# A change to a kernel

A Trainium2 kernel in raw Bass. Each change is traced through the code before it is run; then its result is given, and at the end why.

## The inputs

From the reference program:

~~~python
D_MODEL = 2048
BATCH = 1
SEQ = 256
DEPTH = 2
HEAD_DIM = 128
ATTN_WIDTH = D_MODEL // 2
N_HEADS_A = ATTN_WIDTH // HEAD_DIM
IDX_HEADS = 16
IDX_DIM = 64
INDEX_TOPK = 256
Q_BLOCK = 128
REL_BUCKETS = 32
REL_MAX_DIST = 128
CONV_CH = D_MODEL // 2
CONV_WIDTH = 31
POOL_WINDOWS = (2, 4, 8, 16)
POOL_GROUPS = len(POOL_WINDOWS)
POOL_CH = D_MODEL // POOL_GROUPS
N_GROUPS = 4
EXPERTS_PER_GROUP = 4
N_EXPERTS = N_GROUPS * EXPERTS_PER_GROUP
EXPERT_FF = D_MODEL // 4
INNER_TOPK = 2
IN_SPLITS = (ATTN_WIDTH, HEAD_DIM, HEAD_DIM, IDX_HEADS * IDX_DIM, IDX_DIM, IDX_HEADS, 2 * CONV_CH)
IN_WIDTH = sum(IN_SPLITS)
MIX_WIDTH = ATTN_WIDTH + CONV_CH
N_EVEN = (DEPTH + 1) // 2
N_ODD = DEPTH // 2
NORM_EPS = 1e-6
kernel_name = "dsa_conformer_pool_hmoe_hybrid"
_drawn_inputs = setup_inputs
def setup_inputs(seed: int = 0) -> dict:
    key = jax.random.key(seed)
    ks = jax.random.split(key, 24)
    def nrm(k, shape, scale):
        return jax.random.normal(k, shape, jnp.float32) * scale
    def gain(k, shape):
        return 1.0 + 0.05 * jax.random.normal(k, shape, jnp.float32)
    return {
        "x": nrm(ks[0], (BATCH, SEQ, D_MODEL), 1.0),
        "rel_bias": nrm(ks[1], (REL_BUCKETS, N_HEADS_A), 0.5),
        "mix_norm_e": gain(ks[2], (N_EVEN, D_MODEL)),
        "w_in_e": nrm(ks[3], (N_EVEN, D_MODEL, IN_WIDTH), D_MODEL ** -0.5),
        "q_norm_e": gain(ks[4], (N_EVEN, HEAD_DIM)),
        "k_norm_e": gain(ks[5], (N_EVEN, HEAD_DIM)),
        "conv_w_e": nrm(ks[6], (N_EVEN, CONV_WIDTH, CONV_CH), CONV_WIDTH ** -0.5),
        "conv_b_e": nrm(ks[7], (N_EVEN, CONV_CH), 0.02),
        "conv_ln_g_e": gain(ks[8], (N_EVEN, CONV_CH)),
        "conv_ln_b_e": nrm(ks[9], (N_EVEN, CONV_CH), 0.02),
        "w_out_e": nrm(ks[10], (N_EVEN, MIX_WIDTH, D_MODEL), MIX_WIDTH ** -0.5),
        "mix_norm_o": gain(ks[11], (N_ODD, D_MODEL)),
        "pool_w_o": nrm(ks[12], (N_ODD, POOL_GROUPS, POOL_CH, POOL_CH), POOL_CH ** -0.5),
        "pool_scale_o": gain(ks[13], (N_ODD, D_MODEL)),
        "ffn_norm": gain(ks[14], (DEPTH, D_MODEL)),
        "router_group_w": nrm(ks[15], (DEPTH, D_MODEL, N_GROUPS), D_MODEL ** -0.5),
        "router_group_b": nrm(ks[16], (DEPTH, N_GROUPS), 0.01),
        "router_expert_w": nrm(ks[17], (DEPTH, D_MODEL, N_EXPERTS), D_MODEL ** -0.5),
        "router_expert_b": nrm(ks[18], (DEPTH, N_EXPERTS), 0.01),
        "w_gate": nrm(ks[19], (DEPTH, N_EXPERTS, D_MODEL, EXPERT_FF), D_MODEL ** -0.5),
        "w_up": nrm(ks[20], (DEPTH, N_EXPERTS, D_MODEL, EXPERT_FF), D_MODEL ** -0.5),
        "w_down": nrm(ks[21], (DEPTH, N_EXPERTS, EXPERT_FF, D_MODEL), EXPERT_FF ** -0.5),
    }
def setup_inputs(seed=0):
    import zlib
    import numpy as np
    out = dict(_drawn_inputs(seed))
    spreads = {}
    factors = {'q_norm_e': 2.822,
     'k_norm_e': 2.755,
     'conv_ln_b_e': 3.107,
     'router_group_b': 3.613,
     'router_expert_b': 4.706}
    for name, (base, spread) in spreads.items():
        noise = np.random.default_rng([zlib.crc32(name.encode()), seed]).standard_normal(out[name].shape)
        drawn = base * np.exp(spread * noise) if base else spread * noise
        out[name] = __import__('jax').numpy.asarray(drawn.astype(out[name].dtype))
    for name, factor in factors.items():
        out[name] = (out[name] * factor).astype(out[name].dtype)
    return out
~~~

## The kernel

This version passes the check below. Parts that the changes do not touch are left out, as marked.

~~~python
from contextlib import ExitStack
import numpy as np
import concourse.bass as bass
from concourse import mybir
ALU = mybir.AluOpType
ACT = mybir.ActivationFunctionType
F32 = mybir.dt.float32
I32 = mybir.dt.int32
F32R = mybir.dt.float32r
X = mybir.AxisListType.X
P = 128
D = 2048
SEQ = 256
NT = SEQ // P
KC = D // P
HEADS, HD = 8, 128
# ... lines 17 to 36 left out
KVW = 256
IKW = 80
RING = 8
BLK = 4 * 512
HALF = BLK // 2
# ... lines 42 to 44 left out
UNITS = [(0, "g"), (0, "u"), (1, "g"), (0, "d"), (1, "u"), (2, "g"), (1, "d"), (2, "u"), (3, "g"), (2, "d"),
# ... lines 46 to 54 left out
def mixer0_jobs():
# ... lines 56 to 58 left out
    jobs += [("a1", (0, 1)), ("g1", (4, 5)), ("q0", (2, 3)), ("q1", (0, 1))]
# ... lines 60 to 62 left out
    jobs += [(f"oT{i}", (4 + i,)) for i in range(4)]
    jobs += [("wa0", (2, 3)), ("wa1", (0, 1)), ("wa2", (4, 5)), ("wa3", (6, 7)), ("mean", (2,)), ("var", (3,)), ("rstd", (2,))]
    jobs += [("wc0", (0, 1)), ("wc1", (4, 5)), ("wc2", (6, 7)), ("wc3", (0, 1))]
    return jobs
JOBS = mixer0_jobs()
# ... lines 68 to 77 stand in the diff
def indexer_heads(i):
    if i < 4:
        return 0, [8 * (i // 2) + 2 * m + i % 2 for m in range(4)]
    i -= 4
    return 1, [4 * (i // 2) + 2 * m + i % 2 for m in range(2)]
def build(nc, a):
    x_in, out = a["x"], a["out"]
    ctx = ExitStack()
    with ctx:
        def sb(name, shape, dt=F32):
            return ctx.enter_context(nc.sbuf_tensor(name, shape, dt))
        def sem(name):
            return ctx.enter_context(nc.semaphore(name))
        x_sb = sb("x_sb", [P, NT, D])
        xn = sb("xn", [P, NT * D])
        split_hi = sb("split_hi", [P, SPLITS, HALF], F32R)
        split_lo = sb("split_lo", [P, SPLITS, HALF], F32R)
        cat = sb("cat", [P, 4 * D], F32R)
        ring = sb("ring", [P, RING, BLK])
# ... lines 97 to 110 left out
        before = const_sb[:, P:2 * P]
# ... lines 112 to 126 left out
        STAGES = 3
        GAIN_AT = CC * (PAD + SEQ) + CC * SEQ
        gain, _ = cut(GAIN_AT, D)
# ... lines 130 to 143 left out
        hsq, o = cut(o, NT, HEADS)
        hms, o = cut(o, NT, HEADS)
        hrs, o = cut(o, NT, HEADS)
        smax, o = cut(o, NT, HEADS)
        ssum, o = cut(o, NT, HEADS)
        srec, o = cut(o, NT, HEADS)
        bias_sb = xn[:, NT * HEADS * HD:].rearrange("p (h s) -> p h s", h=HEADS)
        logits0 = il_relu.rearrange("p a b -> p (a b)").rearrange("p (h s) -> p h s", h=HEADS)
# ... lines 152 to 159 left out
        qn = xn[:, 0:NT * HEADS * HD].rearrange("p (t c) -> p t c", t=NT)
        qT = iqT
        pT0 = qn.rearrange("p t c -> p (t c)")[:, 0:HEADS * P]
        pT1 = iqT.rearrange("p a b -> p (a b)").rearrange("p (s c) -> p s c", s=2)
        def cat_cut(at, a, b):
# ... lines 165 to 171 stand in the diff
        y = [cat[:, (2 + i) * D:(3 + i) * D] for i in range(2)]
        scale_bc = gain
        next_gain, o2 = cut(0, D)
        mixed, o2 = cut(o2, 2, 512)
        band, _ = cut(GAIN_AT + D + STAGES * 512, NT, 4 * SEQ)
        hT32, _ = cut(0, KC, SEQ)
        stage, end = cut(GAIN_AT + D, STAGES, 512)
# ... lines 179 to 203 left out
        rel_sb = conv.rearrange("p a b -> p (a b)")[0:BUCKETS, 1024:1024 + HEADS]
        bias_row = conv.rearrange("p a b -> p (a b)")[0:HEADS, 1536:2048]
        npass_i = sb("npass_i", [P, 4], I32)
        ps = ctx.enter_context(nc.psum_tensor("ps", [P, 8, 512], F32))
# ... lines 208 to 253 left out
        oT_out = sem("oT_out")
        attn_lo = sem("attn_lo")
# ... lines 256 to 264 left out
        mixer_in = [sem(f"mixer_in{s}") for s in range(RING)]
        mixer_hi = sem("mixer_hi")
        mixer_lo = sem("mixer_lo")
        mixer_used = sem("mixer_used")
        pool_hi = sem("pool_hi")
        pool_lo = sem("pool_lo")
        normed_hi = sem("normed_hi")
        conv_hi = sem("conv_hi")
# ... lines 273 to 278 stand in the diff
        pooled_hi = sem("pooled_hi")
        pool_in = [sem(f"pool_in{s}") for s in range(NG)]
        moe = []
        for l in range(2):
            moe.append({n: sem(f"{n}_{l}") for n in (
# ... lines 284 to 287 left out
            moe[l]["in"] = [sem(f"moe_in{l}_{s}") for s in range(RING)]
# ... lines 289 to 293 left out
        def kvi_block(kq):
            def parts(slot):
                out = []
                for h in range(2):
                    rows = slice(4 * kq + 2 * h, 4 * kq + 2 * h + 2)
                    both = ring[:, slot, h * HALF:h * HALF + 2 * (KVW + IKW)].rearrange("p (k n) -> p k n", k=2)
                    out.append((both[:, :, 0:KVW], w_in[:, rows, K0:K0 + KVW]))
                    out.append((both[:, :, KVW:KVW + IKW], w_in[:, rows, IK0:IK0 + IKW]))
# ... lines 302 to 309 left out
        DIRECT0 = len(mixer_blocks)
        for half in (0, 2):
            mixer_blocks += [out_block(half + q, n) for n in range(4) for q in range(2)]
        NMIX = len(mixer_blocks)
        MOE0 = [NMIX, NMIX + ROUND + NG]
        POOL0 = NMIX + ROUND
# ... lines 316 to 321 stand in the diff
            e, kind = UNITS[j // 4]
            name, rows = {"g": ("w_gate", KC), "u": ("w_up", KC), "d": ("w_down", FC)}[kind]
            w = a[name][l].rearrange("e (p k) n -> p e (k n)", k=rows)
            return w[:, bass.ds(g * EPG + e, 1), (j % 4) * BLK:(j % 4 + 1) * BLK]
        def unit_done(eng, l, p, e, kind):
            eng.wait_ge(moe[l]["used"], p * (2 * PASS_BLOCKS) + (8 * (UNITS.index((e, kind)) + 1) + SPLITS))
        def moe_slot(l, j):
            return (MOE0[l] + j) % RING
# ... lines 330 to 335 stand in the diff
        for i in range(12):
            heads_before.append(heads_before[-1] + len(indexer_heads(i)[1]))
        def emptied(name):
            kind, i = name.rstrip("0123456789"), int(name[-1] if name[-1].isdigit() else 0)
            if name in ("il10", "il11"):
                i = int(name[2:])
            return {"a": (u_done, i + 1), "g": (th_done, i + 1), "flip": (bias_out, i + 1), "kvi": (k_scaled, 2), "iq": (iq_out, i + 1),
# ... lines 343 to 349 stand in the diff
                    .then_inc(router_in, 16)
                eng.dma_start(router_b[:, cols], a[f"router_{name}_b"][l:l + 1, :].partition_broadcast(P)) \
                    .then_inc(router_in, 16)
        block = ctx.enter_context(nc.Block())
        @block.sync
        def _(sp):
            for t in range(NT):
                sp.dma_start(x_sb[:, t, :], x_in[0, t * P:(t + 1) * P, :]).then_inc(x_loaded[t], 16)
            sp.dma_start(gain, a["mix_norm_e"].partition_broadcast(P)).then_inc(gain_in, 16)
            def small_loads():
                for dst, name in ((rel_sb, "rel_bias"), (one_hot, "one_hot")):
                    sp.dma_start(dst, a[name]).then_inc(rows_in, 16)
                row = lambda name, n: a[name][0].rearrange("(c p) -> c p", p=P)
                for at, src, n in ((V_CB, row("conv_b_e", CC), CC), (V_LG, row("conv_ln_g_e", CC), CC),
                                   (V_LB, row("conv_ln_b_e", CC), CC), (V_QN, a["q_norm_e"], 1),
                                   (V_KN, a["k_norm_e"], 1)):
                    sp.dma_start(vec_rows[at:at + n, 0, :], src).then_inc(rows_in, 16)
                taps = a["conv_w_e"][0].rearrange("w (c p) -> (w c) p", p=P)
                for h in range(2):
                    sp.dma_start(vec_rows[0:CW_HALF, 1 + h, :], taps[h * CW_HALF:(h + 1) * CW_HALF, :]).then_inc(rows_in, 16)
                load_router(sp, 0)
            for b, parts in enumerate(mixer_blocks):
                s = b % RING
# ... lines 373 to 379 stand in the diff
                sp.dma_start(ring[:, moe_slot(l, j):moe_slot(l, j) + 1, :], moe_source(l, g, j)) \
                    .then_inc(moe[l]["in"][moe_slot(l, j)], 16)
            def stream_round(l, base):
                split = moe[l]["lo"]
                with sp.Fori(0, NG - 1) as g:
                    for j in range(RING, PASS_BLOCKS):
                        sp.wait_ge(split, g * (2 * PASS_BLOCKS) + 2 * (base + j - RING + 1))
                        if UNITS[j // 4] == (0, "d") and j % 4 == 0:
                            sp.sem_inc(down_started, 1)
                        load_moe(l, g, j)
                    for j in range(RING):
                        sp.wait_ge(split, g * (2 * PASS_BLOCKS) + 2 * (base + PASS_BLOCKS + j - RING + 1))
                        load_moe(l, g + 1, j)
                for j in range(RING, PASS_BLOCKS):
                    sp.wait_ge(split, 2 * ((NG - 1) * PASS_BLOCKS + base + j - RING + 1))
                    load_moe(l, NG - 1, j)
            for l in range(2):
# ... lines 397 to 403 stand in the diff
                        sp.wait_ge(pool_lo, 2 * (owner - POOL0 + 1))
                    load_moe(l, 0, j)
                stream_round(l, 0)
                sp.wait_ge(moe[l]["route_done"], 1)
                more = sp.value_load(npass_i[0:1, 2 * l + 1:2 * l + 2], min_val=0, max_val=NG)
                with sp.If(more > 0):
                    for j in range(RING):
                        sp.wait_ge(moe[l]["lo"], 2 * (ROUND + j - RING + 1))
                        load_moe(l, 0, j)
                    stream_round(l, ROUND)
                if l == 0:
                    splits_more = more * (2 * PASS_BLOCKS)
                    for g in range(NG):
                        sp.wait_ge(moe[0]["lo"], splits_more + 2 * (ROUND - RING + g + 1))
                        sp.dma_start(ring[:, (POOL0 + g) % RING, :].rearrange("p (k n) -> p k n", k=4),
                                     a["pool_w_o"][0, g].rearrange("(k p) n -> p k n", p=P)) \
                            .then_inc(pool_in[g], 16)
                else:
                    for i in range(8):
                        t, b = i // 4, i % 4
                        sp.wait_ge(moe[1]["x_moved"], more * 8 + (8 * (NG - 1) + i + 2))
                        cols = slice(b * 512, (b + 1) * 512)
                        sp.dma_start(out[0, t * P:(t + 1) * P, cols], x_sb[:, t, cols]).then_inc(x_stored, 16)
            sp.wait_ge(x_stored, 16 * 8)
        @block.gpsimd
        def _(pool):
            def root(i):
                pool.wait_ge(sum_done, i + 1)
                nc.gpsimd.tensor_scalar(meansq[:, i], sumsq[:, i], 1.0 / D, EPS, ALU.mult, ALU.add) \
# ... lines 433 to 436 left out
            def head_root(n, dst, tmp, src, width):
                nc.gpsimd.tensor_scalar(tmp, src, 1.0 / HD, EPS, ALU.mult, ALU.add).then_inc(head_ms, 1)
# ... lines 439 to 444 left out
            for i in range(2):
                for t in range(NT):
                    pool.wait_ge(hsq_done, NT * i + t + 1)
                    heads = slice(4 * i, 4 * i + 4)
# ... lines 449 to 467 left out
        def _(act):
            def copy(out, in_, scale=1.0):
                return nc.scalar.activation(out, in_, ACT.Copy, scale=scale)
            act.dma_start(const_sb[:], a["const"]).then_inc(ident_in, 16)
            def norm(i, blocks):
                for t, b, signal, count in blocks:
                    act.wait_ge(signal, count)
                    nc.scalar.activation(xn[:, t * D + b * 512:t * D + (b + 1) * 512], x_sb[:, t, b * 512:(b + 1) * 512],
# ... lines 476 to 479 left out
            norm(0, [(t, b, x_loaded[t], 16) for t in range(NT) for b in range(4)])
            def wait_job(name):
                wait_for_job(act, name)
# ... lines 483 to 489 stand in the diff
                        act.wait_ge(mixer_used, u - SPLITS + 1)
                    copy(split_hi[:, u % SPLITS, 0:n], raw_half(b % RING, u % 2, n)).then_inc(mixer_hi, 1)
                at[0] = end
            def split_past(name, more):
                split_to(STREAM_END[name] + more)
            for q in range(8):
                t, kq = q // 4, q % 4
                act.wait_ge(xT_done, q + 1)
                copy(hT[0][:, 4 * kq:4 * kq + 4, t * P:(t + 1) * P],
                     ps[:, q, :].rearrange("p (k s) -> p k s", k=4)).then_inc(normed_hi, 1)
            def gate_tanh(i):
# ... lines 501 to 503 left out
                first = BANKS[f"g{i}"][0]
# ... lines 505 to 508 left out
            copy(vec_sb[:, 0:V_LG], ps[:, 2, 0:V_LG])
            copy(vec_sb[:, V_LG:V_QN], ps[:, 2, V_LG:V_QN], 0.5)
            copy(vec_sb[:, V_QN:V_ROWS], ps[:, 2, V_QN:V_ROWS])
            copy(cw_sb[:], ps[:, 2, 64:64 + CW_ROWS], 0.5).then_inc(vec_out, 1)
            act.wait_ge(vec_done, 2)
            copy(bias_row, ps[0:HEADS, 3, :]).then_inc(vec_out, 1)
            act.wait_ge(vec_out, 2)
            act.dma_start(bias_dram, bias_row).then_inc(bias_stored, 16)
            split_past("a0", 4)
            act.wait_ge(bias_stored, 16)
            act.dma_start(bias_up, bass.AP(tensor=bias_dram.tensor, offset=0,
                                           ap=[[1, P], [512, HEADS], [1, SEQ]])).then_inc(bias_loaded, 16)
            split_past("g0", 3)
            gate_tanh(0)
            def flipped_out(i):
                wait_job(f"flip{i}")
                copy(bias_sb[:, 4 * i:4 * i + 4, :].rearrange("p h s -> p (h s)"),
# ... lines 526 to 533 left out
            for h in range(2):
                copy(ik2[:, :, h * ID:(h + 1) * ID], ps[:, 6:8, KVW:KVW + ID])
            copy(iw_sb, ps[:, 6:8, KVW + ID:KVW + IKW], IH ** -0.5 * ID ** -0.5).then_inc(kvi_out, 1)
# ... lines 537 to 540 left out
            split_past("kvi", 7)
            wait_job("kT")
            copy(kT, ps[:, 0, 0:SEQ], vec_sb[:, V_KN:V_KN + 1])
            copy(ikT, ps[:, 0, SEQ:2 * SEQ]).then_inc(kT_out, 1)
            def iq_copy(i):
                wait_job(f"iq{i}")
                first = BANKS[f"iq{i}"][0]
                copy(iqT[:, 4 * i:4 * i + 4, :].rearrange("p c s -> p (c s)"),
                     ps[:, first:first + 2, :].rearrange("p b n -> p (b n)")).then_inc(iq_out, 1)
            split_past("iq0", 2)
            iq_copy(0)
            split_past("iq1", 2)
            iq_copy(1)
            for i in range(12):
                split_past("iq1", 4 + i)
# ... lines 556 to 558 left out
                nc.scalar.activation(il_relu[:, i % 2, :], ps[:, BANKS[f"il{i}"][0], :], ACT.Relu).then_inc(relu_done, 1)
            split_past("g1", 3)
            gate_tanh(1)
            def q_squares(i):
                wait_job(f"q{i}")
                for t in range(NT):
                    nc.scalar.activation(qn[:, t, 512 * i:512 * i + 512], ps[:, BANKS[f"q{i}"][t], :], ACT.Square).then_inc(qsq_done, 1)
            def q_out(i):
                t, hq = i // 2, i % 2
                wait_job(f"qT{i}")
                copy(qT[:, 4 * hq:4 * hq + 4, t * P:(t + 1) * P],
                     ps[:, BANKS[f"qT{i}"][0], :].rearrange("p (h s) -> p h s", h=4),
# ... lines 571 to 577 stand in the diff
            for t, lg in enumerate((logits0, bias_sb)):
                act.wait_ge(logit_step, 5 + 3 * t)
                for h in range(HEADS):
# ... lines 581 to 583 left out
            for t, lg in enumerate((logits0, bias_sb)):
                act.wait_ge(prob_step, t + 1)
                for h in range(HEADS):
                    last = copy(lg[:, h, :], lg[:, h, :], srec[:, t, h:h + 1])
                last.then_inc(prob_done, 1)
            for i in range(6):
                wait_job(f"pT{i}")
                dst = pT0[:, i * 512:(i + 1) * 512] if i < 2 else pT1[:, (i - 2) // 2, (i % 2) * 512:(i % 2) * 512 + 512]
                copy(dst, ps[:, BANKS[f"pT{i}"][0], :]).then_inc(pT_out, 1)
            split_past("q1", 4)
# ... lines 594 to 607 stand in the diff
            for j in range(4):
                act.wait_ge(ln_step, 5 + j)
                for c in (2 * j, 2 * j + 1):
# ... lines 611 to 620 left out
            split_to(STREAM_END["wc3"])
            def moe_act(l):
# ... lines 623 to 629 left out
                for q in range(0, 8, 2):
                    t, kq = q // 4, q % 4
                    act.wait_ge(xT_done, 8 * (1 + l) + q + 1)
                    copy(hT32[:, 4 * kq:4 * kq + 4, t * P:(t + 1) * P], ps[:, q, :].rearrange("p (k s) -> p k s", k=4)) \
                        .then_inc(xT_out, 1)
                def split(p, first, last):
                    for u in range(first, last):
                        if u % 2 == 0:
                            act.wait_ge(m["in"][moe_slot(l, u // 2)],
                                        p * (16 * PASS_BLOCKS // RING) + 16 * (u // 2 // RING + 1))
                        act.wait_ge(m["used"], p * (2 * PASS_BLOCKS) + (u + 1))
                        copy(split_hi[:, u % SPLITS, :], raw_half(moe_slot(l, u // 2), u % 2)).then_inc(m["hi"], 1)
# ... lines 642 to 657 left out
                def y_hi():
                    for b in range(4):
                        copy(y[0][:, b * 512:(b + 1) * 512], ps[:, BANK_Y + b, :]).then_inc(m["y_hi"], 1)
                def one_pass(p, first_pass=False):
                    def turned(e):
                        act.wait_ge(m["actT_done"], p * EPG + (e + 1))
                        copy(actT[0], ps[:, BANK_T, :].rearrange("p (k s) -> p k s", k=FC)).then_inc(m["actT_hi"], 1)
# ... lines 665 to 671 left out
                    for u in range(4, 19):
                        split(p, u, u + 1)
                        if not first_pass and u - 3 in SCATTER_AT:
# ... lines 675 to 680 left out
                            copy(stage[:, i % STAGES, :], ps[:, BANK_Y + i % 4, :]).then_inc(m["staged"], 1)
# ... lines 682 to 685 left out
                    copy(comb_slot, ps[:, BANK_T, NT * P:NT * P + EPG]).then_inc(m["misc_out"], 1)
# ... lines 687 to 714 left out
            for u in range(2 * NG):
                if u == SPLITS:
                    for i in range(8):
                        act.wait_ge(dT_done, i + 1)
                        copy(dT[0][:, 2 * i:2 * i + 2, :], ps[:, i, :].rearrange("p (c s) -> p c s", c=2)).then_inc(pooled_hi, 1)
# ... lines 720 to 723 left out
                copy(split_hi[:, u % SPLITS, :], raw_half((POOL0 + u // 2) % RING, u % 2)).then_inc(pool_hi, 1)
            moe_act(1)
        @block.vector
        def _(dve):
# ... lines 728 to 736 left out
            def norm(i, permuted):
# ... lines 738 to 744 left out
                for n in range(4):
                    t, h = (n // 2, n % 2) if permuted else (n % 2, n // 2)
                    dst, src, by = xn[:, t * D:(t + 1) * D], x_sb[:, t, :], next_gain if i == 3 else gain
                    if permuted:
                        half = slice(8 * h, 8 * h + 8)
                        dst = dst.rearrange("p (k j) -> p k j", k=KC)[:, half, :]
                        src, by = [z.rearrange("p (j k) -> p k j", k=KC)[:, half, :] for z in (src, by)]
                    else:
                        half = slice(h * D // 2, (h + 1) * D // 2)
                        dst, src, by = dst[:, half], src[:, half], by[:, half]
                    stt(out=dst, in0=src, scalar=rstd[:, i, t:t + 1], in1=by, op0=ALU.mult, op1=ALU.mult).then_inc(xn_done, 1)
            def low(dst, full, hi):
                return tt(dst, full, hi.bitcast(F32), ALU.subtract)
            def split_channels():
                for q in range(8):
                    t, kq = q // 4, q % 4
                    at = (slice(None), slice(4 * kq, 4 * kq + 4), slice(t * P, (t + 1) * P))
                    dve.wait_ge(normed_hi, q + 1)
                    low(hT[1][at], ps[:, q, :].rearrange("p (k s) -> p k s", k=4), hT[0][at]).then_inc(xT_out, 1)
# ... lines 764 to 776 left out
            def convolve(more):
                end = min(at[1] + more, taps_open[0])
                for n in range(at[1], end):
                    c, w = conv_ops[n]
                    tap = cw_sb[:, w * CC + c:w * CC + c + 1]
                    if w == 0:
                        ts(conv[:, c, :], uT[:, c, 0:SEQ], tap, vec_sb[:, V_CB + c:V_CB + c + 1], ALU.mult, ALU.add) \
                            .then_inc(conv_step, 1)
                    else:
                        dve.wait_ge(conv_step, n - 1)
                        stt(out=conv[:, c, :], in0=uT[:, c, w:w + SEQ], scalar=tap, in1=conv[:, c, :],
                            op0=ALU.mult, op1=ALU.add).then_inc(conv_step, 1)
# ... lines 789 to 795 stand in the diff
                    convolve(taps)
                at[0] = end
            def split_past(name, more, taps=0):
                split_to(STREAM_END[name] + more, taps)
            def gated_input(i):
                wait_job(f"a{i}")
                dve.wait_ge(th_done, i + 1)
                first = BANKS[f"a{i}"][0]
# ... lines 804 to 808 left out
            def normalise_q(i):
# ... lines 810 to 814 left out
                convolve(2)
                for t in range(NT):
                    dve.wait_ge(head_rs, 2 + NT * i + t)
                    r = hrs[:, t, 4 * i:4 * i + 4].unsqueeze(2).to_broadcast([P, 4, HD])
                    tt(qn[:, t, 512 * i:512 * i + 512].rearrange("p (h d) -> p h d", h=4),
                       ps[:, BANKS[f"q{i}"][t], :].rearrange("p (h d) -> p h d", h=4), r, ALU.mult).then_inc(qn_done, 1)
            nc.vector.memset(uT[:, :, 0:PAD], 0.0)
            split_past("g0", 3)
            dve.wait_ge(vec_out, 1)
            gated_input(0)
            split_past("kvi", 3, 2)
# ... lines 826 to 848 left out
            for r in range(TOPK // 8):
                split_past("g1", r)
                if r == 4:
                    gated_input(1)
                for t in range(NT):
                    S = (t + 1) * P
                    src = picked if r else score
                    if r:
                        dve.wait_ge(topk_step, n - 2)
                    nc.vector.max(top8[:, t, :], src[:, t, 0:S]).then_inc(topk_step, 1)
                    n += 1
                    dve.wait_ge(topk_step, n)
                    nc.vector.match_replace(picked[:, t, 0:S], top8[:, t, :], src[:, t, 0:S], TAKEN).then_inc(topk_step, 1)
                    n += 1
            split_past("q0", 0)
# ... lines 864 to 872 left out
            split_past("q0", 1)
            dve.wait_ge(topk_step, n + 4)
            dve.wait_ge(bias_out, 2)
            for t, (dst, src) in enumerate(((logits0, bias_sb[:, :, P:SEQ]), (bias_sb, bias_sb))):
                S = (t + 1) * P
                tt(dst, src, picked[:, t, 0:S].unsqueeze(1).to_broadcast([P, HEADS, S]), ALU.add).then_inc(logit_step, 1)
                dve.wait_ge(logit_step, t + 1)
            split_past("q0", 3)
# ... lines 881 to 887 stand in the diff
                wait_job(f"lg{t}")
                first, end = BANKS[f"lg{t}"][0], BANKS[f"lg{t}"][-1] + 1
                src = ps[:, first:end, :].rearrange("p b n -> p (b n)")
                stt(out=flat, in0=src, scalar=HD ** -0.5, in1=flat, op0=ALU.mult, op1=ALU.add).then_inc(logit_step, 1)
# ... lines 892 to 894 left out
                ts(smax[:, t, :], hms[:, t, :], -1.0, None, ALU.mult).then_inc(logit_step, 1)
            for t in range(NT):
                convolve(8)
# ... lines 898 to 910 stand in the diff
            def add_job(name):
                wait_job(name)
# ... lines 913 to 921 stand in the diff
            dve.wait_ge(ln_step, 1)
# ... lines 923 to 929 stand in the diff
            for t in range(NT):
                ts(rstd_diag[:, t, :], ident, rstd_conv[:, t:t + 1], None, ALU.mult).then_inc(diag_done, 1)
            add_job("wa3")
            def scale_conv(j):
# ... lines 934 to 936 left out
                tt(two, two, ps[:, BANKS["rstd"][0], 0:SEQ].unsqueeze(1).to_broadcast([P, 2, SEQ]), ALU.mult).then_inc(ln_step, 1)
# ... lines 938 to 942 left out
            def lo_of_conv(j):
                dve.wait_ge(conv_hi, j + 1)
                two = slice(2 * j, 2 * j + 2)
                low(convT[1][:, two, :], conv[:, two, :], convT[0][:, two, :]).then_inc(conv_lo, 1)
# ... lines 947 to 958 left out
            for n in range(4):
                split_past(f"wc{n}", min(2, 4 * (3 - n)))
                if n == 0:
                    dve.wait_ge(x_added, 8)
                add_job(f"wc{n}")
            def moe_dve(l):
# ... lines 965 to 989 left out
                src = ps[:, 2, 0:64].rearrange("p (t c) -> p t c", t=NT)[:, :, 0:20]
# ... lines 991 to 1044 left out
                def slots_lo(p, q):
                    dve.wait_ge(m["slots_hi"], p * 4 + (q + 1))
                    part = (slice(None), slice(4 * q, 4 * q + 4))
                    low(hgT[1][part], ps[:, GATHER_BANK[q], :].rearrange("p (k s) -> p k s", k=4), hgT[0][part]) \
                        .then_inc(m["gather_out"], 1)
                def y_lo(p, b):
                    dve.wait_ge(m["y_hi"], p * 4 + (b + 1))
                    cols = slice(b * 512, (b + 1) * 512)
                    low(y[1][:, cols], ps[:, BANK_Y + b, :], y[0][:, cols]).then_inc(m["y_lo"], 1)
# ... lines 1054 to 1060 left out
                def one_pass(p, first_pass=False):
# ... lines 1062 to 1073 left out
                    def turned_lo(e):
                        dve.wait_ge(m["actT_hi"], p * EPG + (e + 1))
                        low(actT[1], ps[:, BANK_T, :].rearrange("p (k s) -> p k s", k=FC), actT[0]).then_inc(m["actT_out"], 1)
# ... lines 1077 to 1143 left out
        def _(pe):
            mm = nc.tensor.matmul
# ... lines 1146 to 1149 left out
            def turn_vectors():
# ... lines 1151 to 1155 left out
                mm(ps[0:HEADS, 3, :], rel_sb, one_hot, start=True, stop=True).then_inc(vec_done, 1)
# ... lines 1157 to 1165 left out
            def start_job(name):
                for b in BANKS[name]:
                    if (owner := owner_before(name, b)) is not None:
                        signal, count = emptied(owner)
                        pe.wait_ge(signal, count)
# ... lines 1171 to 1179 left out
            def next_unit(k, n, off=0):
                pe.wait_ge(mixer_lo, stream[0] + 1)
# ... lines 1182 to 1186 left out
            def channels_job(name, between=lambda q: None):
                start_job(name)
                for q in range(8):
                    between(q)
                    w = next_unit(2, 512)
                    for k in range(2):
                        first, end = q == 0 and k == 0, q == 7 and k == 1
                        for c in range(4):
                            last = product(ps[:, BANKS[name][c // 2], (c % 2) * SEQ:(c % 2 + 1) * SEQ],
                                           pick_parts(w, ALL, k, slice(c * P, (c + 1) * P)), pick_parts(hT, ALL, 2 * q + k),
                                           first and c % 2 == 0, end, skip_group_check=True)
                    last.then_inc(mixer_used, 1)
            def tokens_job(name, between=lambda q: None):
                start_job(name)
                for q in range(8):
                    between(q)
                    w = next_unit(2, 512)
                    for k in range(2):
                        for t, b in enumerate(BANKS[name]):
                            last = product(ps[:, b, :], pick_parts(hT, ALL, 2 * q + k, slice(t * P, (t + 1) * P)),
                                           pick_parts(w, ALL, k), q == 0 and k == 0, q == 7 and k == 1)
                    last.then_inc(mixer_used, 1)
            def kvi_job(between):
                start_job("kvi")
                for q in range(8):
                    between(q)
                    w = next_unit(2, KVW + IKW)
                    for k in range(2):
                        for t, b in enumerate(BANKS["kvi"]):
                            last = product(ps[:, b, 0:KVW + IKW], pick_parts(hT, ALL, 2 * q + k, slice(t * P, (t + 1) * P)),
                                           pick_parts(w, ALL, k), q == 0 and k == 0, q == 7 and k == 1)
                    last.then_inc(mixer_used, 1)
            def out_job(name, parts, between=lambda q: None):
                start_job(name)
                for q in range(4):
                    between(q)
                    w = next_unit(2, 512)
                    for k in range(2):
                        for t, b in enumerate(BANKS[name]):
# ... lines 1226 to 1231 stand in the diff
                for t in range(NT):
                    turn(ps[:, 0, t * P:(t + 1) * P], k_sb[:, t, :])
                for t in range(NT):
                    last = turn(ps[:, 0, SEQ + t * P:SEQ + (t + 1) * P], ik2[:, t, :])
                last.then_inc(job_done, 1)
            def flip_bias(i):
# ... lines 1238 to 1240 left out
                for c in range(2):
                    heads = slice(4 * i + 2 * c, 4 * i + 2 * c + 2)
                    last = mm(ps[:, 2 + c, :], upside, bias_up[:, heads, :].rearrange("p h s -> p (h s)"), start=True, stop=True)
                last.then_inc(job_done, 1)
            def indexer(i):
# ... lines 1246 to 1248 left out
                for m, h in enumerate(heads):
                    rows = slice((h % 2) * ID, (h % 2 + 1) * ID)
                    last = mm(ps[:, BANKS[f"il{i}"][0], m * S:(m + 1) * S], iqT[rows, h // 2, t * P:(t + 1) * P],
                              ikT[rows, 0:S], start=True, stop=True)
                last.then_inc(job_done, 1)
            def turn_q(i):
                start_job(f"qT{i}")
                t, hq = i // 2, i % 2
                pe.wait_ge(qn_done, 2 * hq + t + 1)
                for h in range(4):
                    last = turn(ps[:, BANKS[f"qT{i}"][0], h * P:(h + 1) * P], qn[:, t, (4 * hq + h) * HD:(4 * hq + h + 1) * HD])
                last.then_inc(job_done, 1)
            def logits(t):
# ... lines 1262 to 1265 left out
                for h in range(HEADS):
# ... lines 1267 to 1269 left out
            def turn_probs(i):
                start_job(f"pT{i}")
                t, st, hq = (0, 0, i) if i < 2 else (1, (i - 2) // 2, i % 2)
# ... lines 1273 to 1277 left out
            def attend(i):
                start_job(f"oT{i}")
                t, hq = i // 2, i % 2
# ... lines 1281 to 1319 left out
            def beside_wa3(q):
# ... lines 1321 to 1332 left out
            tokens_job("q1")
            for i in range(4):
                turn_q(i)
            for t in range(NT):
                logits(t)
            for i in range(6):
# ... lines 1339 to 1348 stand in the diff
                pe.wait_ge(squared, h + 1)
                squares_sum(h)
            start_job("rstd")
            pe.wait_ge(diag_done, NT)
            for t in range(NT):
                last = mm(ps[:, BANKS["rstd"][0], t * P:(t + 1) * P], ones[:], rstd_diag[:, t, :], start=True, stop=True)
            last.then_inc(job_done, 1)
            out_job("wc0", convT, lambda q: pe.wait_ge(conv_lo, q + 1))
            for n in range(1, 4):
                out_job(f"wc{n}", convT)
            def moe_pe(l):
# ... lines 1360 to 1363 left out
                for t in range(NT):
                    for k in range(KC):
                        last = mm(ps[:, 2, 32 * t:32 * t + 20], hT32[:, k, t * P:(t + 1) * P], router_w[:, k, :],
# ... lines 1367 to 1369 left out
                mm(ps[:, BANK_T, 0:NG], before, oneh[:, 0, :], start=True, stop=True)
                mm(ps[:, BANK_T, 8:8 + NG], ones[:], oneh[:, 0, :], start=True, stop=False)
                mm(ps[:, BANK_T, 8:8 + NG], before, oneh[:, 1, :], start=False, stop=True)
                mm(ps[:, BANK_T, 16:16 + NG], ones[:], oneh[:, 0, :], start=True, stop=False)
                mm(ps[:, BANK_T, 16:16 + NG], ones[:], oneh[:, 1, :], start=False, stop=True).then_inc(m["rank_done"], 1)
                def gather(p, quads=range(4)):
                    pe.wait_ge(m["pick_ready"], p + 1)
                    for q in quads:
                        if q >= 2:
                            pe.wait_ge(m["gather_out"], p * 4 + (q - 1))
                        for k in range(4 * q, 4 * q + 4):
                            for t in range(NT):
                                last = mm(ps[:, GATHER_BANK[q], (k % 4) * P:(k % 4 + 1) * P],
                                          xn[:, t * D + k * P:t * D + (k + 1) * P], pick[:, t, :],
# ... lines 1384 to 1463 left out
            for c in range(KC):
                if c % 8 == 0:
                    pe.wait_ge(xn_done, 4 * 2 + 2 * (c // 8) + 2)
                bank, off, g = c // 2, (c % 2) * SEQ, c // 4
# ... lines 1468 to 1487 left out
    before = (i[:, None] < i[None, :]).astype(np.float32)
# ... lines 1489 to 1518 left out
~~~

## The check

Each version is built for the chip and then run in the instruction-level simulator with its race detector on. The run must end, and the outputs must be finite and agree with the reference within bounds. A version can fail by a data race, a semaphore race, a deadlock, NaN or inf, wrong values, a read of memory that it has not written, or a refusal by the build. The simulator fills memory that was never written with NaN and refuses most reads of bytes that still belong to an earlier tile.

## Change 1, to the kernel above

~~~diff
--- before.py
+++ after.py
@@ -68,10 +68,11 @@
 JOB_AT = {name: i for i, (name, _) in enumerate(JOBS)}
 BANKS = dict(JOBS)
 STREAM = [(name, 8) for name in ("a0", "g0", "kvi", "iq0", "iq1", "a1", "g1", "q0", "q1")]
-STREAM += [(f"wa{n}", 4) for n in range(4)] + [(f"wc{n}", 4) for n in range(4)]
+STREAM += [(f"wc{n}", 4) for n in range(4)]
+DIRECT = [f"wa{n}" for n in range(4)]
 STREAM_END = {name: sum(k for _, k in STREAM[:i + 1]) for i, (name, _) in enumerate(STREAM)}
 def job_number(name):
-    return sum(n not in STREAM_END for n, _ in JOBS[:JOB_AT[name] + 1])
+    return sum(n not in STREAM_END and n not in DIRECT for n, _ in JOBS[:JOB_AT[name] + 1])
 def owner_before(name, bank):
     before = [n for n, banks in JOBS[:JOB_AT[name]] if bank in banks]
     return before[-1] if before else None
@@ -165,7 +166,7 @@
             return [cat[:, at + i * a * b:at + (i + 1) * a * b].rearrange("p (a b) -> p a b", b=b) for i in range(2)]
         hT = cat_cut(0, KC, SEQ)
         convT = cat_cut(0, CC, SEQ)
-        attnT = cat_cut(2 * D, HEADS, SEQ)
+        attnT = xn[:, NT * HEADS * HD:].rearrange("p (h s) -> p h s", h=HEADS)
         dT = cat_cut(0, KC, SEQ)
         hgT = cat_cut(0, KC, P)
         actT = cat_cut(2 * D, FC, P)
@@ -273,6 +274,7 @@
         conv_lo = sem("conv_lo")
         ident_in = sem("ident_in")
         gain_in = sem("gain_in")
+        direct_used = sem("direct_used")
         diag_done = sem("diag_done")
         gained = sem("gained")
         squared = sem("squared")
@@ -316,6 +318,14 @@
         kvi_at = range(8, 12)
         def mixer_landed(b):
             return 16 * sum(4 if c in kvi_at else 1 for c in range(b % RING, b + 1, RING))
+        DIRECT_BLOCKS = range(DIRECT0, DIRECT0 + 8)
+        def split_block(u):
+            return u // 2 if u // 2 < DIRECT0 else u // 2 + len(DIRECT_BLOCKS)
+        def wait_block_free(eng, b):
+            if b in DIRECT_BLOCKS:
+                eng.wait_ge(direct_used, b - DIRECT0 + 1)
+            else:
+                eng.wait_ge(mixer_lo, 2 * (b + 1 - (len(DIRECT_BLOCKS) if b > DIRECT0 else 0)))
         def raw_half(slot, half, n=HALF):
             return ring[:, slot, half * HALF:half * HALF + n]
         def moe_source(l, g, j):
@@ -330,6 +340,8 @@
         def wait_for_job(eng, name):
             if name in STREAM_END:
                 eng.wait_ge(mixer_used, STREAM_END[name])
+            elif name in DIRECT:
+                eng.wait_ge(direct_used, 2 * DIRECT.index(name) + 2)
             else:
                 eng.wait_ge(job_done, job_number(name))
         heads_before = [0]
@@ -343,7 +355,7 @@
                     "kT": (kT_out, 1), "il": (relu_done, i + 1), "q": (qn_done, 2 * i + 2), "qT": (qT_out, i + 1),
                     "lg": (logit_step, 3 + 3 * i), "mean": (ln_step, 1), "var": (ln_step, 4), "rstd": (ln_step, 8),
                     "wa": (x_added, 2 * i + 2), "wc": (x_added, 2 * i + 10), "pT": (pT_out, i + 1),
-                    "oT": (attn_lo, i + 1)}[kind]
+                    "oT": (oT_out, i + 1)}[kind]
         def load_router(eng, l):
             for cols, name in ((slice(0, NG), "group"), (slice(NG, 20), "expert")):
                 eng.dma_start(router_w[:, :, cols], a[f"router_{name}_w"][l].rearrange("(p k) g -> p k g", k=KC)) \
@@ -373,7 +385,7 @@
                 if b == RING // 2:
                     small_loads()
                 if b >= RING:
-                    sp.wait_ge(mixer_lo, 2 * (b - RING + 1))
+                    wait_block_free(sp, b - RING)
                 for dst, src in parts(s):
                     sp.dma_start(dst, src).then_inc(mixer_in[s], 16)
             def load_moe(l, g, j):
@@ -397,7 +409,7 @@
                 for j in range(RING):
                     owner = MOE0[l] + j - RING
                     if l == 0:
-                        sp.wait_ge(mixer_lo, 2 * (owner + 1))
+                        wait_block_free(sp, owner)
                     elif owner < POOL0:
                         sp.wait_ge(moe[0]["lo"], splits_more + 2 * (owner - MOE0[0] + 1))
                     else:
@@ -483,7 +495,7 @@
             at = [0]
             def split_to(end):
                 for u in range(at[0], end):
-                    b, n = u // 2, 2 * (KVW + IKW) if u // 2 in kvi_at else HALF
+                    b, n = split_block(u), 2 * (KVW + IKW) if u // 2 in kvi_at else HALF
                     if u % 2 == 0:
                         act.wait_ge(mixer_in[b % RING], mixer_landed(b))
                     if u >= SPLITS:
@@ -571,7 +583,7 @@
                      vec_sb[:, V_QN:V_QN + 1]).then_inc(qT_out, 1)
             split_past("q0", 2)
             q_squares(0)
-            split_past("q1", 2)
+            split_past("q1", 0)
             q_squares(1)
             for i in range(4):
                 q_out(i)
@@ -594,14 +606,12 @@
             for i in range(4):
                 t, hq = i // 2, i % 2
                 wait_job(f"oT{i}")
-                copy(attnT[0][:, 4 * hq:4 * hq + 4, t * P:(t + 1) * P],
+                copy(attnT[:, 4 * hq:4 * hq + 4, t * P:(t + 1) * P],
                      ps[:, BANKS[f"oT{i}"][0], :].rearrange("p (h s) -> p h s", h=4)).then_inc(oT_out, 1)
-            split_past("wa3", 0)
             for h in range(2):
                 act.wait_ge(ln_step, 2 + h)
                 half = slice(4 * h, 4 * h + 4)
                 nc.scalar.activation(vsq[:, half, :], conv[:, half, :], ACT.Square).then_inc(squared, 1)
-            split_past("wa3", 4)
             def hi_of_conv(j):
                 act.wait_ge(conv_done, j + 1)
                 copy(convT[0][:, 2 * j:2 * j + 2, :], conv[:, 2 * j:2 * j + 2, :]).then_inc(conv_hi, 1)
@@ -789,7 +799,7 @@
                 at[1] = end
             def split_to(end, taps=0):
                 for u in range(at[0], end):
-                    b, n = u // 2, 2 * (KVW + IKW) if u // 2 in kvi_at else HALF
+                    b, n = split_block(u), 2 * (KVW + IKW) if u // 2 in kvi_at else HALF
                     dve.wait_ge(mixer_hi, u + 1)
                     low(split_lo[:, u % SPLITS, 0:n], raw_half(b % RING, u % 2, n), split_hi[:, u % SPLITS, 0:n]) \
                         .then_inc(mixer_lo, 1)
@@ -881,7 +891,6 @@
             normalise_q(0)
             split_past("q1", 0, 3)
             normalise_q(1)
-            split_past("q1", 2, 2)
             flat0 = logits0.rearrange("p h s -> p (h s)")
             flat1 = bias_sb.rearrange("p h s -> p (h s)")
             for t, (flat, lg) in enumerate(((flat0, logits0), (flat1, bias_sb))):
@@ -898,13 +907,6 @@
                 dve.wait_ge(exp_done, t + 1)
                 nc.vector.reciprocal(srec[:, t, :], ssum[:, t, :]).then_inc(prob_step, 1)
             convolve(20)
-            split_past("q1", 4, 2)
-            for i in range(4):
-                t, hq = i // 2, i % 2
-                part = (slice(None), slice(4 * hq, 4 * hq + 4), slice(t * P, (t + 1) * P))
-                dve.wait_ge(oT_out, i + 1)
-                low(attnT[1][part], ps[:, BANKS[f"oT{i}"][0], :].rearrange("p (h s) -> p h s", h=4), attnT[0][part]) \
-                    .then_inc(attn_lo, 1)
             def add_x(n, t, bank):
                 cols = x_sb[:, t, n * 512:(n + 1) * 512]
                 tt(cols, ps[:, bank, :], cols, ALU.add).then_inc(x_added, 1)
@@ -913,9 +915,8 @@
                 for t, bank in enumerate(BANKS[name]):
                     add_x(int(name[-1]), t, bank)
             for n in range(3):
-                split_past(f"wa{n}", 2, 6)
+                convolve(36)
                 add_job(f"wa{n}")
-            split_past("wa3", 0, 6)
             convolve(CONV_TAPS)
             wait_job("mean")
             ts(mean_sb, ps[:, BANKS["mean"][0], 0:SEQ], 1.0 / CCH, None, ALU.mult).then_inc(ln_step, 1)
@@ -923,7 +924,6 @@
             for h in range(2):
                 half = conv[:, 4 * h:4 * h + 4, :]
                 tt(half, half, mean_sb.unsqueeze(1).to_broadcast([P, 4, SEQ]), ALU.subtract).then_inc(ln_step, 1)
-            split_past("wa3", 4)
             wait_job("var")
             ts(rvar, ps[:, BANKS["var"][0], 0:NT], 1.0 / CCH, EPS, ALU.mult, ALU.add).then_inc(ln_step, 1)
             dve.wait_ge(ln_pool, 1)
@@ -1226,6 +1226,20 @@
                             last = product(ps[:, b, :], pick_parts(parts, ALL, 2 * q + k, slice(t * P, (t + 1) * P)),
                                            pick_parts(w, ALL, k), q == 0 and k == 0, q == 3 and k == 1)
                     last.then_inc(mixer_used, 1)
+            def direct_job(name, src, between=lambda q: None):
+                start_job(name)
+                for q in range(4):
+                    between(q)
+                    b = DIRECT0 + 2 * int(name[-1]) + q // 2
+                    if q % 2 == 0:
+                        pe.wait_ge(mixer_in[b % RING], mixer_landed(b))
+                    w = raw_half(b % RING, q % 2).rearrange("p (k n) -> p k n", k=2)
+                    for k in range(2):
+                        for t, bank in enumerate(BANKS[name]):
+                            last = mm(ps[:, bank, :], src[:, 2 * q + k, t * P:(t + 1) * P], w[:, k, :],
+                                      start=q == 0 and k == 0, stop=q == 3 and k == 1)
+                    if q % 2:
+                        last.then_inc(direct_used, 1)
             def turn_k():
                 start_job("kT")
                 pe.wait_ge(k_scaled, 2)
@@ -1339,10 +1353,10 @@
                 turn_probs(i)
             for i in range(4):
                 attend(i)
-            pe.wait_ge(attn_lo, 4)
+            pe.wait_ge(oT_out, 4)
             for n in range(3):
-                out_job(f"wa{n}", attnT)
-            out_job("wa3", attnT, beside_wa3)
+                direct_job(f"wa{n}", attnT)
+            direct_job("wa3", attnT, beside_wa3)
             pe.wait_ge(conv_step, CONV_TAPS)
             channel_sum("mean", conv, 1)
             for h in range(2):
~~~

### Trace

1. The hunks, in order.
- `STREAM` loses `wa0..wa3`. `DIRECT` names them, and `job_number` excludes them.
- `attnT` moves from a hi/lo pair in `cat` to one F32 view, `xn[:, 2048:4096]`.
- A new semaphore `direct_used` is added.
- `DIRECT_BLOCKS`, `split_block` and `wait_block_free` are new, affecting the ring slots.
- `wait_for_job` gets a direct branch, and `emptied("oT")` uses `oT_out`.
- SP's ring waits and the layer-0 MoE preload use `wait_block_free`.
- ACT and DVE `split_to` use `split_block`.
- ACT: `split_past("q1", 2)` becomes `split_past("q1", 0)`. The copy to `attnT` is single, and both `wa3` splits go.
- DVE: the `q1` splits (2 and 4), the `attnT` low halves and the `wa` splits go. `convolve(36)` takes their place.
- PE: `direct_job` reads `raw_half` and increments `direct_used`. `pe.wait_ge(oT_out, 4)` replaces the `attn_lo` wait.

2. Block and unit numbers. The stream has nine 8-unit jobs before the output projection, so `STREAM_END["q1"]` = 72 and `DIRECT0` = 36 blocks. The `wa` blocks are 36..43 and the `wc` blocks 44..51. `STREAM_END["wc3"]` = 72 + 16 = 88. `split_block(71)` = 35, `split_block(72)` = 36 + 8 = 44, and `split_block(87)` = 43 + 8 = 51. The mapping skips exactly the direct blocks.

3. Does `wait_block_free` ask for the right counts? Block 35: `mixer_lo` >= 72. Block 36: `direct_used` >= 1. Block 43: `direct_used` >= 8. Block 44: `mixer_lo` >= 2·(45-8) = 74, which is units 72 and 73. Block 51: 88. The test `b > DIRECT0` sees no direct block, because those leave through the first branch. The counts are right.

4. Does `direct_job` count match? The increment comes at q = 1 and q = 3, two per job, eight in all. `wait_for_job("wa0")` asks for 2 and `wa3` for 8. The block is `DIRECT0 + 2n + q // 2`, and `mixer_blocks` lists `out_block(half + q, n)` with q fastest, so wa0 reads blocks 36 and 37, and wa3 reads 42 and 43. Start and stop flags fall on the first and last matmul of each bank. The accumulation closes correctly.

5. Is the matmul legal? `attnT` and `ring` are both F32 in SBUF, and the output is 512 fp32 columns in one bank. `flip_bias` already runs an F32 product of that width. Nothing here would be refused.

6. Does `attnT` overwrite live data? `bias_sb` is the same `xn[:, 2048:4096]`, holding the t = 1 probabilities. Its last readers are the `turn_probs` products for i = 2..5. ACT writes `attnT` only after `wait_job("oT0")`, a PE job issued after every pT job. The Trainium skill's TensorE page says matmuls complete in program order, so those reads are over. `pT0` is `xn[:, 0:1024]`, which does not overlap.

7. PSUM hand-over. wa2 takes banks 4, 5 from oT0 and oT1, and wa3 takes 6, 7 from oT2 and oT3. `emptied` now gives `oT_out` i+1, incremented by the ACT copy, and no DVE read of those banks remains. This also replaces the removed `attn_lo` wait.

8. `q1` on ACT: `split_past("q1", 0)` splits up to unit 72, and `q_squares(1)` waits `mixer_used` >= 72. DVE reaches 72 through `split_past("q1", 0, 3)`. PE can finish q1.

9. The next ACT split. Between the pT copies and the oT copies the printed kernel has `split_past("q1", 4)`, the line just before the hunk that starts at old line 594. The diff edits the earlier ACT call with 2 and the DVE call with 4, but not this ACT call. It still runs `split_to(76)`, so u runs 72, 73, 74, 75. Which blocks are these now? Before the change they were 36 and 37, halves of wa0. Now `split_block(72)` = 44 and `split_block(74)` = 45, halves of wc0.

10. What does unit 72 need? `act.wait_ge(mixer_in[b % RING], mixer_landed(b))` with b = 44 is slot 4. Blocks 4, 12, 20, 28, 36, 44 share it, none in `kvi_at`, so it waits for 16·6 = 96. After block 36 lands the semaphore stands at 80. The last 16 come only from the DMA of block 44.

11. When does SP issue block 44? In the block loop `b >= RING` gives `wait_block_free(sp, 36)`, which is `direct_used` >= 1. Blocks 36..43 are issued before that, the last one on `mixer_lo` >= 72, which DVE provides. SP then stands at block 44 until wa0's first block has been consumed.

12. Who makes `direct_used` 1? Only `direct_job("wa0")` at q = 1. PE reaches it after `pe.wait_ge(oT_out, 4)`. The `oT_out` increments come from the ACT copies into `attnT`, which follow `split_past("q1", 4)` in ACT's program. ACT is stopped at unit 72, with `oT_out` = 0.

13. Could something else break the ring? The ACT copies for oT are the only printed increments of `oT_out`, and `mixer_in[4]` is raised only by the slot's DMAs. The cycle is ACT waits for the block 44 DMA, SP waits for `direct_used` 1, PE waits for `oT_out` 4, and ACT must pass its split to give it. No timing choice enters. PE's attend jobs may finish, which gives `job_done` but not `oT_out`.

14. Remaining places. DVE has `convolve(36)` and then `add_job("wa0")`, which waits for `direct_used` 2 and so stalls too. The `mean` and `var` jobs lie behind the wa jobs on PE. The later `convT` writes into `cat` follow `conv_done`, which depends on the `rstd` job, after the last `hT` read. The MoE preload asks for `mixer_lo` 74 to 88, which matches the stream. The MoE use of `SPLITS` offsets lies in omitted lines and is not judged.

15. Weighing. The buffer move, counts and banks hold. The unchanged ACT `split_past("q1", 4)` now refers to wc0 weights that cannot be loaded until wa0 has run, while wa0 needs copies behind that split. The cycle is certain on every schedule and is met before any output is stored. The forecast is a deadlock of ACT, SP and PE.

Verdict before the run: it deadlocks (chance of passing: 4 in 100).

### Result

The version deadlocked.

~~~text
DeadlockException: Deadlock detected!
simulate(): machine quiescent with 20 timeline(s) still parked — deadlock:
  core 0 I-161: parked on SemWait { wait: SyncWait { sync_type: semaphore, id: 173, ant_name: Some("direct_used"), wait_mode: sem_ge_imm, wait_value: Some(1), wait_reg: None }, receive_overhead_ns: 0 }
  core 0 I-1873: parked on SemWait { wait: SyncWait { sync_type: semaphore, id: 146, ant_name: Some("ln_step"), wait_mode: sem_ge_imm, wait_value: Some(4), wait_reg: None }, receive_overhead_ns: 35 }
  core 0 I-2335: parked on SemWait { wait: SyncWait { sync_type: semaphore, id: 159, ant_name: Some("mixer_in4"), wait_mode: sem_ge_imm, wait_value: Some(96), wait_reg: None }, receive_overhead_ns: 4 }
  core 0 I-4905: parked on SemWait { wait: SyncWait { sync_type: semaphore, id: 173, ant_name: Some("direct_used"), wait_mode: sem_ge_imm, wait_value: Some(2), wait_reg: None }, receive_overhead_ns: 7 }
[cut]
~~~

## Trying a fix

Steps 9 to 12 found this. `mixer_in4` at 96 is ACT's unit 72, `direct_used` 1 is SP's, `direct_used` 2 is DVE's; `ln_step` 4 is likely Pool's, and the rest is cut. The `wc0` split must follow the `oT` copies, at the old `wa3` places.

~~~diff
--- before.py
+++ after.py
@@ -603,5 +603,4 @@
                 dst = pT0[:, i * 512:(i + 1) * 512] if i < 2 else pT1[:, (i - 2) // 2, (i % 2) * 512:(i % 2) * 512 + 512]
                 copy(dst, ps[:, BANKS[f"pT{i}"][0], :]).then_inc(pT_out, 1)
-            split_past("q1", 4)
             for i in range(4):
                 t, hq = i // 2, i % 2
@@ -613,4 +612,5 @@
                 half = slice(4 * h, 4 * h + 4)
                 nc.scalar.activation(vsq[:, half, :], conv[:, half, :], ACT.Square).then_inc(squared, 1)
+            split_past("q1", 4)
             def hi_of_conv(j):
                 act.wait_ge(conv_done, j + 1)
@@ -925,4 +925,5 @@
                 half = conv[:, 4 * h:4 * h + 4, :]
                 tt(half, half, mean_sb.unsqueeze(1).to_broadcast([P, 4, SEQ]), ALU.subtract).then_inc(ln_step, 1)
+            split_past("q1", 4)
             wait_job("var")
             ts(rvar, ps[:, BANKS["var"][0], 0:NT], 1.0 / CCH, EPS, ALU.mult, ALU.add).then_inc(ln_step, 1)
~~~

ACT now gives `oT_out` 4 before it asks for block 44, so PE can raise `direct_used` and SP can load blocks 44 and 45. `squared` is raised before the ACT split, so the DVE split has its `mixer_hi`. Four units of `wc0` are split ahead, as before the change, so the omitted normalisation code meets the same slot state. The remaining risk is a race or an offset in left-out lines, which seems small. Chance of passing: 85 in 100.

The patched version passed the check.

The run confirms that the wait cycle is gone and that no race or wrong value was behind it in the simulator; the patched version was not run on a chip. The patch cures the fault and keeps the direct jobs. It gives up splitting ahead between the `pT` and `oT` copies. "At the old `wa3` places" is one choice: ACT's split has to follow the `oT` copies, and no run tested the DVE hunk alone. Assigning `ln_step` to Pool was a guess at left-out lines. The DVE split gets its `mixer_hi` because DVE raises `ln_step` 2 and 3, for which ACT's squares wait, before that split; raising `squared` before the ACT split serves PE instead.

## Why change 1 failed

The deciding rule comes from the code: a split of a block must come after whatever frees its slot for loading. Before the change these four units were halves of blocks 36 and 37, whose loads waited for `mixer_lo` 58 and 60, counts that DVE had reached from earlier units without any `oT` copy. These semaphore waits cannot be met on a chip either, so it would hang there.

The trace in hindsight. The forecast of a deadlock was right, and steps 9 to 12 decided it. Recounting gives blocks 36 to 43 for `wa`, 44 to 51 for `wc`, and `mixer_lo` 74 to 88 for the MoE preload, as written. Step 5 leans on the dtype of `bias_up`, and step 14 on lines around `conv_done`; both are left out. The patched version keeps the new `attnT`, the bank hand-over and the direct counts, so the check accepts those under the simulator.

To carry over. When some blocks leave a shared prefetch stream, recompute what each remaining "past this job by n" call now names, including calls the diff does not touch. Then check that the freeing of that block's slot does not depend on work later in the same engine's program.
